# A change to a kernel

A Trainium2 kernel in Tile. Each change is traced through the code before it is run; then its result is given, and at the end why.

## The reference

~~~python
import numpy as np
def setup_inputs():
    batch, seq, hidden, n_experts, expert_hidden = 16, 512, 512, 8, 2048
    return {
        "x": np.random.randn(batch, seq, hidden).astype(np.float32),
        "router_logits": np.random.randn(batch, seq, n_experts).astype(np.float32),
        "expert_weights": np.random.randn(n_experts, hidden, expert_hidden).astype(np.float32),
    }
def reference(x: np.ndarray, router_logits: np.ndarray,
              expert_weights: np.ndarray) -> np.ndarray:
    logits_max = np.max(router_logits, axis=-1, keepdims=True)
    probs = np.exp(router_logits - logits_max)
    probs = probs / np.sum(probs, axis=-1, keepdims=True)
    batch, seq, hidden = x.shape
    n_experts = expert_weights.shape[0]
    expert_hidden = expert_weights.shape[2]
    output = np.zeros((batch, seq, expert_hidden), dtype=np.float32)
    for e in range(n_experts):
        expert_out = np.matmul(x, expert_weights[e])
        output += probs[:, :, e:e+1] * expert_out
    return output.astype(np.float32)
import numpy as _np_drawn
_drawn = setup_inputs
def setup_inputs():
    _np_drawn.random.seed(117245765)
    return _drawn()
~~~

## The kernel

This version passes the check below.

~~~python
from contextlib import ExitStack, contextmanager
from itertools import count
import concourse.bass as bass
import concourse.tile as tile
from concourse import bass_utils, mybir
from concourse.bass import ds, ts
from concourse._compat import with_exitstack
@with_exitstack
def kernel_body(
    ctx: ExitStack,
    tc: tile.TileContext,
    x: bass.AP,
    router_logits: bass.AP,
    expert_weights: bass.AP,
    out: bass.AP,
):
    nc = tc.nc
    P = 128
    f16 = mybir.dt.float16
    f32 = mybir.dt.float32
    ADD, SUB, MUL = mybir.AluOpType.add, mybir.AluOpType.subtract, mybir.AluOpType.mult
    AX = mybir.AxisListType.X
    B, S, H = x.shape
    E, _, EH = expert_weights.shape
    T = B * S
    C = H // P
    HE = E // 2
    NB = 512
    NH = EH // 2
    WARM = 13
    HQ = 256
    NHQ = T // HQ
    NI = NHQ // 2
    assert E == 8 and C == 4 and NH == 2 * NB
    x_f = x.flatten_outer_dims()
    out_f = out.flatten_outer_dims()
    dram = ctx.enter_context(tc.tile_pool(name="dram", bufs=1, space=bass.MemoryType.DRAM))
    wpool = ctx.enter_context(tc.tile_pool(name="wpool", bufs=15))
    zpool = ctx.enter_context(tc.tile_pool(name="zpool", bufs=10))
    xpool = ctx.enter_context(tc.tile_pool(name="xpool", bufs=8))
    hpool = ctx.enter_context(tc.tile_pool(name="hpool", bufs=1))
    cpool = ctx.enter_context(tc.tile_pool(name="cpool", bufs=1))
    K8 = 2 * C
    BLOCKS = ((0, 0), (1, 0), (0, 1), (1, 1))
    used = {i: -1 for i in range(15)}
    places = {}
    turn = count()
    def share(**sizes):
        order = sorted(used, key=used.get)
        for use, n in sizes.items():
            places[use], order = [order[:n], 0], order[n:]
    def h_tile(shape, dtype, use="any"):
        mine, i = places[use]
        places[use][1] = (i + 1) % len(mine)
        used[mine[i]] = next(turn)
        return hpool.tile(shape, dtype, name="h", tag=f"h{mine[i]}")
    share(any=15)
    tiny = cpool.tile([P, 1], f32, name="tiny")
    nc.vector.memset(tiny, 0.0)
    nc.scalar.activation(out=tiny, in_=tiny, func=mybir.ActivationFunctionType.Exp)
    with tc.tile_pool(name="psum0", bufs=1, space=bass.MemoryType.PSUM) as psum0:
        zero = h_tile([P, NB], f16)
        nc.vector.memset(zero, 0.0)
        every = psum0.tile([P, 8, NB], f32, name="every")
        for i in range(WARM):
            nc.tensor.matmul(every[:, i % 8, :], zero[:, 0:P], zero, start=True, stop=True)
    psum = ctx.enter_context(tc.tile_pool(name="psum", bufs=8, space=bass.MemoryType.PSUM))
    last = {}
    pinned = [True]
    def note(i):
        last[i.ins.engine] = i.ins
    def dve(i):
        note(i)
        if pinned[0]:
            tc.keep_in_program_order(i)
    def tt(o, a, b, op):
        dve(nc.vector.tensor_tensor(out=o, in0=a, in1=b, op=op))
    @contextmanager
    def behind():
        with ExitStack() as stack:
            for i in list(last.values()):
                stack.enter_context(tc.issue_after(i))
            yield
    def sp(o, i):
        note(nc.sync.dma_start(out=o, in_=i))
    def pool(o, i):
        note(nc.gpsimd.dma_start(out=o, in_=i))
    def bank():
        return psum.tile([P, NB], f32, name="ps", tag="ps")
    def mm(ps, z, w, start, stop):
        nc.tensor.matmul(ps, z, w, start=start, stop=stop, skip_group_check=True)
    stored = {}
    def new_w():
        return wpool.tile([P, K8, NB], f16, name="w", tag="w")
    def cast_w(q, kn, e, t):
        k, n = kn
        pool(t[:, ds(e * C, C), :],
             expert_weights[(q // 10 - 1) * HE + 2 * k + e, :,
                            ds((q % 10 - 1) * NH + n * NB, NB)].rearrange("(c p) n -> p c n", p=P))
    def load(what, kn, gate=True):
        t = new_w()
        if gate:
            dve(nc.vector.memset(t.rearrange("p (e c) n -> p e c n", e=2)[:, :, 0, 0:2], 0.0))
        if (what, kn) in stored:
            pool(t, stored[what, kn])
        else:
            for e in range(2):
                cast_w(what, kn, e, t)
        return t
    def store(what, kn, t):
        stored[what, kn] = d = dram.tile([P, K8, NB], f16, name=f"wd{what}_{kn[0]}{kn[1]}")
        sp(d, t)
    def inner_weights(b, t3=None):
        t1 = new_w()
        tt(t1, b[0, 1], b[0, 0], SUB)
        yield
        t2 = new_w()
        tt(t2, b[1, 1], t1, SUB)
        t4 = new_w()
        tt(t4, t2, b[1, 0], SUB)
        yield
        t3 = t3 or b[0, 1]
        tt(t3, b[1, 1], b[0, 1], SUB)
        return {1: b[0, 0], 2: b[1, 0], 3: b[1, 1], 4: t4, 5: t1, 6: t2, 7: t3}
    def softmax(lg, J):
        mx = h_tile([P, J], f32)
        dve(nc.vector.tensor_reduce(out=mx, in_=lg, axis=AX, op=mybir.AluOpType.max))
        tt(lg, lg, mx.unsqueeze(2).to_broadcast([P, J, E]), SUB)
        nc.scalar.activation(out=lg, in_=lg, func=mybir.ActivationFunctionType.Exp)
        sm = h_tile([P, J], f32)
        dve(nc.vector.tensor_reduce(out=sm, in_=lg, axis=AX, op=ADD))
        dve(nc.vector.reciprocal(out=sm, in_=sm))
        pf = h_tile([P, E, J], f32)
        tt(pf, lg.rearrange("p j e -> p e j"), sm.unsqueeze(1).to_broadcast([P, E, J]), MUL)
        return pf
    lg_f = router_logits.flatten_outer_dims()
    P2, P1, PQ = 0, HE, 2 * HE
    xs0 = new_w()
    def cast_x(j):
        pool(xs0[:, ds(j, 2), :], x_f[ds(early[j], 2 * P), :].rearrange("(j p) h -> p j h", p=P))
    early = [2 * HQ * (j // 2) + P * (j % 2) for j in range(8)]
    lg0 = []
    for t in range(2):
        lg0.append(cpool.tile([P, 4, E], f32, name=f"lg0_{t}"))
        for j in range(0, 4, 2):
            sp(lg0[t][:, ds(j, 2)], lg_f[ds(early[4 * t + j], 2 * P), :].rearrange("(j p) e -> p j e", p=P))
    cast_x(0)
    cast_x(2)
    ident = cpool.tile([P, P], f16, name="ident")
    nc.vector.memset(ident, 1.0)
    nc.gpsimd.affine_select(out=ident, in_=ident, compare_op=mybir.AluOpType.is_equal, fill=0.0, base=0,
                            pattern=[[-1, P]], channel_multiplier=1)
    b11 = {kn: new_w() for kn in BLOCKS}
    with behind():
        for kn in BLOCKS[:3]:
            for e in range(2):
                cast_w(11, kn, e, b11[kn])
    cast_x(4)
    cast_x(6)
    for e in range(2):
        cast_w(11, BLOCKS[3], e, b11[BLOCKS[3]])
    def early_p(t):
        pf = softmax(lg0[t], 4)
        ph = cpool.tile([P, HE, 4], f16, name=f"ph0_{t}")
        dve(nc.vector.tensor_copy(ph, pf[:, 0:HE]))
        return ph
    def diag(p):
        d = h_tile([P, 4, P], f16)
        tt(d, ident.unsqueeze(1).to_broadcast([P, 4, P]), p.to_broadcast([P, 4, P]), MUL)
        return d
    def evacuate(o, ps, i):
        if i % 2:
            note(nc.scalar.copy(o, ps))
        else:
            dve(nc.vector.tensor_copy(o, ps))
    z0 = [zpool.tile([P, HE, C, P], f16, name="z", tag="z") for j in range(4)]
    ph0 = [early_p(0)]
    def diag_e(e):
        return diag(ph0[0][:, e].unsqueeze(2))
    def early_z0(e, d):
        for j in range(4):
            ps = bank()
            for c in range(C):
                mm(ps[:, ds(c * P, P)], xs0[:, j, ds(c * P, P)], d[:, j], c == 0, c == C - 1)
            evacuate(z0[j][:, e], ps.rearrange("p (c t) -> p c t", c=C), j)
    z1 = [[zpool.tile([P, 2, C, HQ], f16, name="z", tag="z") for k in range(2)] for t in range(2)]
    def diag_j(j):
        return diag(ph0[1][:, :, ds(j % 4, 1)])
    def early_z1(j, d):
        for k in range(2):
            for c in range(0, C, 2):
                ps = bank()
                for i in range(2):
                    mm(ps[:, ds(i * 2 * P, 2 * P)], xs0[:, j, ds((c + i) * P, P)],
                       d[:, ds(2 * k, 2)].rearrange("p e t -> p (e t)"), i == 0, i == 1)
                evacuate(z1[j // 2 - 2][k][:, :, ds(c, 2), ds(j % 2 * P, P)],
                         ps.rearrange("p (c e t) -> p e c t", c=2, e=2), c // 2)
    R = 4
    J = HQ // R
    p_dram = dram.tile([NHQ, 3 * HE, HQ], f16, name="p_dram")
    lg_v = lg_f.rearrange("(h r j) e -> r h j e", r=R, j=J)
    lg_all = h_tile([P, J, E], f32)
    for r in range(R):
        sp(lg_all[ds(r * NHQ, NHQ)], lg_v[r])
    def softmax_of_all():
        pf = softmax(lg_all, J)
        ph = h_tile([P, 3 * HE, J], f16)
        nc.scalar.copy(ph[:, 0:HE], pf[:, HE:E])
        nc.scalar.copy(ph[:, HE:2 * HE], pf[:, 0:HE])
        tt(ph[:, 2 * HE:], pf[:, 0:HE], pf[:, HE:E], ADD)
        for r in range(R):
            sp(p_dram[:, :, ds(r * J, J)], ph[ds(r * NHQ, NHQ)])
    x_dram = {}
    x_new = []
    def load_x(h):
        xT = xpool.tile([P, C, HQ], f16, name="xT", tag="x")
        if h in x_dram:
            sp(xT, x_dram[h])
        else:
            xs = h_tile([P, HQ // P, H], f16, "xs")
            pool(xs, x_f[ds(h * HQ, HQ), :].rearrange("(j p) h -> p j h", p=P))
            for j in range(HQ // P):
                note(nc.sync.dma_start_transpose(out=xT[:, :, ds(j * P, P)], in_=xs[:, j, :]))
            x_new.append((h, xT))
        return xT
    def store_x():
        while x_new:
            h, xT = x_new.pop()
            x_dram[h] = dram.tile([P, C, HQ], f16, name=f"x_{h}")
            sp(x_dram[h], xT)
    def load_p(h, first):
        pT = xpool.tile([P, HE, HQ], f16, name="pT", tag="x")
        sp(pT, p_dram[h, ds(first, HE), :].partition_broadcast(P))
        return pT
    def mul(xT, pT, e0, ne, t0, nt):
        z = zpool.tile([P, ne, C, nt], f16, name="z", tag="z")
        tt(z, xT[:, :, ds(t0, nt)].unsqueeze(1).to_broadcast([P, ne, C, nt]),
           pT[:, ds(e0, ne), ds(t0, nt)].unsqueeze(2).to_broadcast([P, ne, C, nt]), MUL)
        return z.rearrange("p e c t -> p (e c) t")
    kept = {r: [dram.tile([2, HQ, NB], f32, name=f"kept{r}_{i}") for i in range(NI)] for r in (1, 2, 5)}
    def half(use="any"):
        return h_tile([P, NB], f32, use)
    def out_rows(i, odd, u, cols, n):
        return out_f[ds((2 * i + odd) * HQ + u * P, P), ds(cols * NH + n * NB, NB)]
    def to_kept(r, i, u, n, t):
        if r == 4:
            sp(out_rows(i, 1, u, 0, n), t)
        else:
            sp(kept[r][i][n, ds(u * P, P), :], t)
    def from_kept(r, i, u, n, use):
        t = half(use)
        sp(t, kept[r][i][n, ds(u * P, P), :])
        return t
    def sub_product(r, odd, first, w, prep, start=0, zs=None):
        for d in range(start, NI // 2):
            if zs:
                (a11, a12), (a21, a22) = zs
                zs = None
            else:
                hs = [4 * d + odd, 4 * d + 2 + odd]
                xp = [(load_x(h), load_p(h, first)) for h in hs]
                a11, a12 = (mul(*xp[0], e0, 2, 0, HQ) for e0 in (0, 2))
                a21, a22 = (mul(*xp[1], e0, 2, 0, HQ) for e0 in (0, 2))
            def new(a, b, op):
                z = zpool.tile([P, K8, HQ], f16, name="z", tag="z")
                tt(z, a, b, op)
                return z
            s1 = new(a21, a22, ADD)
            s2 = new(s1, a11, SUB)
            s4 = new(a12, s2, SUB)
            tt(a21, a11, a21, SUB)
            z = {1: a11, 2: a12, 3: s4, 4: a22, 5: s1, 6: s2, 7: a21}
            for u in range(HQ // P):
                banks = {}
                def prod(p, b, start=True):
                    if start:
                        banks[b] = bank()
                    for k in range(K8):
                        mm(banks[b], z[p][:, k, ds(u * P, P)], w[p][:, k, :], start and k == 0, k == K8 - 1)
                    return banks[b]
                def keep(ps):
                    t = half("r")
                    nc.scalar.copy(t, ps)
                    return t
                def put(t, n, a, b, op):
                    o = half("o")
                    tt(o, a, b, op)
                    to_kept(r, 2 * d + t, u, n, o)
                r1 = keep(prod(1, "x"))
                put(0, 0, prod(2, "b"), r1, ADD)
                r5 = keep(prod(5, "q"))
                r2 = keep(prod(6, "x", False))
                put(0, 1, prod(3, "q", False), r2, ADD)
                prod(7, "x", False)
                r3 = keep(banks["x"])
                put(1, 1, banks["x"], r5, ADD)
                put(1, 0, r3, prod(4, "d"), SUB)
            with behind():
                store_x()
                next(prep, None)
        for _ in prep:
            pass
    ready = {}
    def finish(g):
        try:
            while True:
                next(g)
        except StopIteration as e:
            return e.value
    ds_ = [diag_e(0), diag_e(1)]
    early_z0(0, ds_[0])
    for n in range(2):
        ps = [bank() for _ in range(4)]
        for e in range(HE):
            if n == 0 and e < HE - 1:
                if e < 2:
                    ds_.append(diag_e(e + 2))
                early_z0(e + 1, ds_[e + 1])
            for j in range(4):
                for c in range(C):
                    mm(ps[j], z0[j][:, e, c], b11[e // 2, n][:, e % 2 * C + c, :],
                       e + c == 0, e == HE - 1 and c == C - 1)
        if n == 0:
            ph0.append(early_p(1))
            ds_ = [diag_j(j) for j in range(4, 6)]
            softmax_of_all()
        for j in range(4):
            o = half()
            nc.scalar.copy(o, ps[j])
            to_kept(1, j // 2, j % 2, n, o)
        for i in range(2):
            early_z1(4 + 2 * n + i, ds_[i])
        if n == 0:
            ds_ = [diag_j(j) for j in range(6, 8)]
            with behind():
                w = finish(inner_weights(b11, new_w()))
    def weights_of_t1():
        b = {}
        for i, kn in enumerate(BLOCKS):
            b[kn] = load(12, kn)
            yield
            tt(b[kn], b[kn], b11[kn], SUB)
            store("t1", kn, b[kn])
        yield
        ready[5] = yield from inner_weights(b)
    pinned[0] = False
    share(xs=3, r=4, o=8)
    sub_product(1, 0, P1, w, weights_of_t1(), 1,
                [[z.rearrange("p e c t -> p (e c) t") for z in zz] for zz in z1])
    def weights_of_21():
        b = {}
        yield
        for kn in BLOCKS:
            b[kn] = load(21, kn)
            yield
            store(21, kn, b[kn])
        yield
        ready[2] = yield from inner_weights(b)
    sub_product(5, 1, PQ, ready[5], weights_of_21())
    def weights_of_t4():
        b = {}
        for i, kn in enumerate(BLOCKS):
            t, t2 = load(22, kn), load("t1", kn)
            if i < 3:
                b[kn] = load(21, kn)
            yield
            tt(t2, t, t2, SUB)
            store(22, kn, t)
            store("t2", kn, t2)
            if i == 3:
                b[kn] = load(21, kn)
                yield
            tt(b[kn], b[kn], t2, SUB)
        yield
        ready[4] = yield from inner_weights(b)
    share(xs=3, r=4, o=8)
    sub_product(2, 0, P2, ready[2], weights_of_t4())
    w6, w7, w3 = {}, {}, {}
    def weights_of_main():
        for kn in BLOCKS:
            t, w7[kn] = load(22, kn), load(12, kn)
            yield
            tt(w7[kn], t, w7[kn], SUB)
        for kn in BLOCKS:
            w6[kn] = load("t2", kn)
        yield
        w3.update({kn: load(22, kn, False) for kn in BLOCKS})
    share(r=4, o=11)
    sub_product(4, 1, P2, ready[4], weights_of_main())
    share(m=5, v=4, u=4, r=2)
    QUARTERS = ((0, 0), (0, 1), (1, 1), (1, 0))
    class Rows:
        def __init__(self, q):
            self.q = q
            self.xa, self.p1a = load_x(2 * q), load_p(2 * q, P1)
            self.xb, self.pqb = load_x(2 * q + 1), load_p(2 * q + 1, PQ)
            self.p1b, self.p2a = load_p(2 * q + 1, P1), load_p(2 * q, P2)
            self.z = {r: [None] * 2 for r in (1, 6, 7, 3)}
            self.m1, self.m5 = {}, {}
        def times(self, r, k, x, p):
            z = zpool.tile([P, 2, C, HQ], f16, name="z", tag="z")
            self.z[r][k] = z.rearrange("p e c t -> p (e c) t")
            tt(z, x.unsqueeze(1).to_broadcast([P, 2, C, HQ]),
               p[:, ds(2 * k, 2)].unsqueeze(2).to_broadcast([P, 2, C, HQ]), MUL)
        def less(self, r, k, a, b):
            tt(self.z[r][k], self.z[a][k], self.z[b][k], SUB)
        def a11(self, k):
            self.times(1, k, self.xa, self.p1a)
        def s2(self, k):
            self.times(6, k, self.xb, self.pqb)
            self.less(6, k, 6, 1)
        def s3(self, k):
            self.times(7, k, self.xb, self.p1b)
            self.less(7, k, 1, 7)
        def s4(self, k):
            self.times(3, k, self.xa, self.p2a)
            self.less(3, k, 3, 6)
        def inner(self):
            def part(r, k, t):
                return self.z[r][k][:, :, ds(t * P, P)]
            (a11, a12), (a21, a22) = [[part(3, k, t) for k in range(2)] for t in range(2)]
            s1, s2, s4, s3 = (part(1, k, t) for k in range(2) for t in range(2))
            tt(s1, a21, a22, ADD)
            tt(s2, s1, a11, SUB)
            tt(s4, a12, s2, SUB)
            tt(s3, a11, a21, SUB)
            return {1: a11, 2: a12, 3: s4, 4: a22, 5: s1, 6: s2, 7: s3}
        def load_kept(self, j):
            tn = QUARTERS[j]
            self.m1[tn] = from_kept(1, self.q, *tn, "m")
            self.m5[tn] = from_kept(5, self.q, *tn, "v")
        def c11(self, j):
            tn = QUARTERS[j]
            m2 = from_kept(2, self.q, *tn, "m")
            tt(m2, self.m1[tn], m2, ADD)
            self.put(0, 0, tn, m2)
        def put(self, odd, cols, tn, o, **how):
            nc.gpsimd.dma_start(out=out_rows(self.q, odd, tn[0], cols, tn[1]), in_=o, **how)
    rows = Rows(0)
    for make in (rows.a11, rows.s2, rows.s3):
        for k in range(2):
            make(k)
    for j in range(2):
        rows.load_kept(j)
        rows.c11(j)
    pinned[0] = True
    o10 = None
    sums = inner_weights(w3)
    for q in range(NI):
        following = Rows(q + 1) if q + 1 < NI else None
        def ahead(make, k, following=following):
            if following:
                getattr(following, make)(k)
        def plain(ps, r, w, tn, start):
            t, n = tn
            for k in range(2 * K8):
                mm(ps, rows.z[r][k // K8][:, k % K8, ds(t * P, P)], w[k // K8, n][:, k % K8, :],
                   start, k == 2 * K8 - 1)
        xs, vs = [], []
        if o10:
            o10()
        for j, tn in enumerate(QUARTERS):
            if j > 1:
                rows.load_kept(j)
                rows.c11(j)
            if j < 2:
                rows.s4(j)
            else:
                ahead("a11", j - 2)
            x = bank()
            nc.scalar.copy(x, rows.m1[tn])
            plain(x, 6, w6, tn, False)
            v = half("u")
            tt(v, x, rows.m5[tn], ADD)
            xs.append(x)
            vs.append(v)
        if q == 1:
            inner3 = finish(sums)
        if q:
            z3 = rows.inner()
        for j, tn in enumerate(QUARTERS):
            x, m5 = xs[j], rows.m5[tn]
            plain(x, 7, w7, tn, False)
            c21 = half("m")
            nc.scalar.copy(c21, x)
            rows.put(1, 0, tn, c21, accum_op=ADD)
            tt(m5, x, m5, ADD)
            rows.put(1, 1, tn, m5)
            if j < 2:
                ahead("s2", j)
        def early(j):
            if following:
                following.load_kept(j)
                following.c11(j)
        ahead("s3", 0)
        if q == 0:
            for j, tn in enumerate(QUARTERS):
                y = bank()
                nc.scalar.copy(y, vs[j])
                plain(y, 3, w3, tn, False)
                nc.scalar.copy(vs[j], y)
                rows.put(0, 1, tn, vs[j])
                if j < 2:
                    early(j)
                    next(sums)
            ahead("s3", 1)
            rows = following
            continue
        banks = {}
        def prod(p, b, seed=None, scale=1.0):
            if b not in banks:
                banks[b] = bank()
                if seed is not None:
                    nc.scalar.mul(banks[b], seed, scale)
            for k in range(K8):
                mm(banks[b], z3[p][:, k, :], inner3[p][:, k, :],
                   p in (1, 5) and k == 0, k == K8 - 1)
            return banks[b]
        def put(j, *args, rows=rows, vs=vs):
            tt(vs[j], *args)
            rows.put(0, 1, QUARTERS[j], vs[j])
        v00, v01, v11, v10 = vs
        x = prod(1, "x")
        r1 = half("r")
        nc.scalar.copy(r1, x)
        put(0, prod(2, "b", v00), r1, ADD)
        early(0)
        r5 = prod(5, "q")
        tt(v11, r5, v11, ADD)
        prod(6, "x")
        tt(v01, x, v01, ADD)
        early(1)
        put(1, prod(3, "q"), v01, ADD)
        prod(7, "x")
        r3 = half("r")
        nc.scalar.copy(r3, x)
        put(2, x, v11, ADD)
        ahead("s3", 1)
        d = prod(4, "d", v10, -1.0)
        def o10(put=put, r3=r3, d=d):
            put(3, r3, d, SUB)
        rows = following
    o10()
_INS = ['x', 'router_logits', 'expert_weights']
_OUTS = [((16, 512, 2048), 'float32')]
def kernel(**inputs):
    import numpy as _np
    import concourse.bacc as _bacc
    import concourse.tile as _tile
    from concourse import mybir as _mybir
    from concourse.bass_utils import run_bass_kernel_spmd as _run
    nc = _bacc.Bacc("TRN2", target_bir_lowering=False, num_devices=1)
    arrays, args = {}, []
    for name in _INS:
        a = _np.ascontiguousarray(inputs[name])
        if a.dtype.kind in "iu":
            a = a.astype(_np.int64)
        arrays[f"in_{name}_dram"] = a
        args.append(nc.dram_tensor(f"in_{name}_dram", a.shape, _mybir.dt.from_np(a.dtype), kind="ExternalInput").ap())
    for i, (shape, dtype) in enumerate(_OUTS):
        dt = _mybir.dt.from_np(_np.dtype(dtype))
        args.append(nc.dram_tensor(f"out_{i}_dram", shape, dt, kind="ExternalOutput").ap())
    with _tile.TileContext(nc) as tc:
        kernel_body(tc, *args)
    r = _run(nc, [arrays], core_ids=[0])
    got = tuple(r.results[0][f"out_{i}_dram"] for i in range(len(_OUTS)))
    return got[0]
~~~

## The check

Each version is built for the chip and then run in the instruction-level simulator with its race detector on. The run must end, and the outputs must be finite and agree with the reference within bounds. A version can fail by a data race, a semaphore race, a deadlock, NaN or inf, wrong values, a read of memory that it has not written, or a refusal by the build. The simulator fills memory that was never written with NaN and refuses most reads of bytes that still belong to an earlier tile. Tile gives a tile its slot at its first write; tiles of one tag take their slots in the order in which the code first writes them, while other ready work may be reordered; a deadlock over slots is found when the kernel is built.

## Change 1, to the kernel above

~~~diff
--- before.py
+++ after.py
@@ -73,6 +73,7 @@
         note(i)
         if pinned[0]:
             tc.keep_in_program_order(i)
+    act = dve
     def tt(o, a, b, op):
         dve(nc.vector.tensor_tensor(out=o, in0=a, in1=b, op=op))
     @contextmanager
@@ -92,11 +93,12 @@
     stored = {}
     def new_w():
         return wpool.tile([P, K8, NB], f16, name="w", tag="w")
-    def cast_w(q, kn, e, t):
+    def cast_w(q, kn, e, t, parts=1):
         k, n = kn
-        pool(t[:, ds(e * C, C), :],
-             expert_weights[(q // 10 - 1) * HE + 2 * k + e, :,
-                            ds((q % 10 - 1) * NH + n * NB, NB)].rearrange("(c p) n -> p c n", p=P))
+        for c in range(0, C, C // parts):
+            pool(t[:, ds(e * C + c, C // parts), :],
+                 expert_weights[(q // 10 - 1) * HE + 2 * k + e, ds(c * P, C * P // parts),
+                                ds((q % 10 - 1) * NH + n * NB, NB)].rearrange("(c p) n -> p c n", p=P))
     def load(what, kn, gate=True):
         t = new_w()
         if gate:
@@ -110,18 +112,24 @@
     def store(what, kn, t):
         stored[what, kn] = d = dram.tile([P, K8, NB], f16, name=f"wd{what}_{kn[0]}{kn[1]}")
         sp(d, t)
-    def inner_weights(b, t3=None):
-        t1 = new_w()
-        tt(t1, b[0, 1], b[0, 0], SUB)
-        yield
-        t2 = new_w()
-        tt(t2, b[1, 1], t1, SUB)
-        t4 = new_w()
-        tt(t4, t2, b[1, 0], SUB)
-        yield
+    def inner_sums(b, t3=None):
         t3 = t3 or b[0, 1]
-        tt(t3, b[1, 1], b[0, 1], SUB)
-        return {1: b[0, 0], 2: b[1, 0], 3: b[1, 1], 4: t4, 5: t1, 6: t2, 7: t3}
+        w = {1: b[0, 0], 2: b[1, 0], 3: b[1, 1], 7: t3}
+        def step(p, x, y):
+            if p not in w:
+                w[p] = new_w()
+            tt(w[p], x, y, SUB)
+        return w, [lambda: step(5, b[0, 1], b[0, 0]), lambda: step(6, b[1, 1], w[5]),
+                   lambda: step(4, w[6], b[1, 0]), lambda: step(7, b[1, 1], b[0, 1])]
+    def inner_weights(b):
+        w, sums = inner_sums(b)
+        sums[0]()
+        yield
+        sums[1]()
+        sums[2]()
+        yield
+        sums[3]()
+        return w
     def softmax(lg, J):
         mx = h_tile([P, J], f32)
         dve(nc.vector.tensor_reduce(out=mx, in_=lg, axis=AX, op=mybir.AluOpType.max))
@@ -154,7 +162,7 @@
     with behind():
         for kn in BLOCKS[:3]:
             for e in range(2):
-                cast_w(11, kn, e, b11[kn])
+                cast_w(11, kn, e, b11[kn], 2 if kn == (0, 0) and e == 0 else 1)
     cast_x(4)
     cast_x(6)
     for e in range(2):
@@ -170,7 +178,7 @@
         return d
     def evacuate(o, ps, i):
         if i % 2:
-            note(nc.scalar.copy(o, ps))
+            act(nc.scalar.copy(o, ps))
         else:
             dve(nc.vector.tensor_copy(o, ps))
     z0 = [zpool.tile([P, HE, C, P], f16, name="z", tag="z") for j in range(4)]
@@ -186,15 +194,14 @@
     z1 = [[zpool.tile([P, 2, C, HQ], f16, name="z", tag="z") for k in range(2)] for t in range(2)]
     def diag_j(j):
         return diag(ph0[1][:, :, ds(j % 4, 1)])
-    def early_z1(j, d):
-        for k in range(2):
-            for c in range(0, C, 2):
-                ps = bank()
-                for i in range(2):
-                    mm(ps[:, ds(i * 2 * P, 2 * P)], xs0[:, j, ds((c + i) * P, P)],
-                       d[:, ds(2 * k, 2)].rearrange("p e t -> p (e t)"), i == 0, i == 1)
-                evacuate(z1[j // 2 - 2][k][:, :, ds(c, 2), ds(j % 2 * P, P)],
-                         ps.rearrange("p (c e t) -> p e c t", c=2, e=2), c // 2)
+    def early_z1(j, k, d):
+        for c in range(0, C, 2):
+            ps = bank()
+            for i in range(2):
+                mm(ps[:, ds(i * 2 * P, 2 * P)], xs0[:, j, ds((c + i) * P, P)],
+                   d[:, ds(2 * k, 2)].rearrange("p e t -> p (e t)"), i == 0, i == 1)
+            evacuate(z1[j // 2 - 2][k][:, :, ds(c, 2), ds(j % 2 * P, P)],
+                     ps.rearrange("p (c e t) -> p e c t", c=2, e=2), c // 2)
     R = 4
     J = HQ // R
     p_dram = dram.tile([NHQ, 3 * HE, HQ], f16, name="p_dram")
@@ -251,7 +258,7 @@
         t = half(use)
         sp(t, kept[r][i][n, ds(u * P, P), :])
         return t
-    def sub_product(r, odd, first, w, prep, start=0, zs=None):
+    def sub_product(r, odd, first, w, prep, start=0, zs=None, rest=()):
         for d in range(start, NI // 2):
             if zs:
                 (a11, a12), (a21, a22) = zs
@@ -269,6 +276,9 @@
             s2 = new(s1, a11, SUB)
             s4 = new(a12, s2, SUB)
             tt(a21, a11, a21, SUB)
+            for make in rest:
+                make()
+            rest = ()
             z = {1: a11, 2: a12, 3: s4, 4: a22, 5: s1, 6: s2, 7: a21}
             for u in range(HQ // P):
                 banks = {}
@@ -316,24 +326,26 @@
                 if e < 2:
                     ds_.append(diag_e(e + 2))
                 early_z0(e + 1, ds_[e + 1])
-            for j in range(4):
-                for c in range(C):
+            for c in range(C):
+                for j in range(4):
                     mm(ps[j], z0[j][:, e, c], b11[e // 2, n][:, e % 2 * C + c, :],
                        e + c == 0, e == HE - 1 and c == C - 1)
+            if n == 1:
+                for j, k in pieces[(0, 2, 5, 8)[e]:(2, 5, 8, 8)[e]]:
+                    early_z1(j, k, ds_[j - 4])
+                if e == 1:
+                    sums[0]()
+        for j in range(4):
+            o = half()
+            act(nc.scalar.copy(o, ps[j]))
+            to_kept(1, j // 2, j % 2, n, o)
         if n == 0:
             ph0.append(early_p(1))
-            ds_ = [diag_j(j) for j in range(4, 6)]
+            ds_ = [diag_j(j) for j in range(4, 8)]
             softmax_of_all()
-        for j in range(4):
-            o = half()
-            nc.scalar.copy(o, ps[j])
-            to_kept(1, j // 2, j % 2, n, o)
-        for i in range(2):
-            early_z1(4 + 2 * n + i, ds_[i])
-        if n == 0:
-            ds_ = [diag_j(j) for j in range(6, 8)]
-            with behind():
-                w = finish(inner_weights(b11, new_w()))
+            pieces = [(j, k) for j in range(4, 8) for k in range(2)]
+            w, sums = inner_sums(b11, new_w())
+    sums[1]()
     def weights_of_t1():
         b = {}
         for i, kn in enumerate(BLOCKS):
@@ -346,7 +358,7 @@
     pinned[0] = False
     share(xs=3, r=4, o=8)
     sub_product(1, 0, P1, w, weights_of_t1(), 1,
-                [[z.rearrange("p e c t -> p (e c) t") for z in zz] for zz in z1])
+                [[z.rearrange("p e c t -> p (e c) t") for z in zz] for zz in z1], (sums[3], sums[2]))
     def weights_of_21():
         b = {}
         yield
@@ -435,7 +447,8 @@
             tt(m2, self.m1[tn], m2, ADD)
             self.put(0, 0, tn, m2)
         def put(self, odd, cols, tn, o, **how):
-            nc.gpsimd.dma_start(out=out_rows(self.q, odd, tn[0], cols, tn[1]), in_=o, **how)
+            queue = nc.sync if self.q == NI - 1 and not how else nc.gpsimd
+            queue.dma_start(out=out_rows(self.q, odd, tn[0], cols, tn[1]), in_=o, **how)
     rows = Rows(0)
     for make in (rows.a11, rows.s2, rows.s3):
         for k in range(2):
@@ -462,13 +475,14 @@
         for j, tn in enumerate(QUARTERS):
             if j > 1:
                 rows.load_kept(j)
+            if j > 1 or q == 1:
                 rows.c11(j)
             if j < 2:
                 rows.s4(j)
             else:
                 ahead("a11", j - 2)
             x = bank()
-            nc.scalar.copy(x, rows.m1[tn])
+            act(nc.scalar.copy(x, rows.m1[tn]))
             plain(x, 6, w6, tn, False)
             v = half("u")
             tt(v, x, rows.m5[tn], ADD)
@@ -482,7 +496,7 @@
             x, m5 = xs[j], rows.m5[tn]
             plain(x, 7, w7, tn, False)
             c21 = half("m")
-            nc.scalar.copy(c21, x)
+            act(nc.scalar.copy(c21, x))
             rows.put(1, 0, tn, c21, accum_op=ADD)
             tt(m5, x, m5, ADD)
             rows.put(1, 1, tn, m5)
@@ -491,14 +505,15 @@
         def early(j):
             if following:
                 following.load_kept(j)
-                following.c11(j)
+                if q:
+                    following.c11(j)
         ahead("s3", 0)
         if q == 0:
             for j, tn in enumerate(QUARTERS):
                 y = bank()
-                nc.scalar.copy(y, vs[j])
+                act(nc.scalar.copy(y, vs[j]))
                 plain(y, 3, w3, tn, False)
-                nc.scalar.copy(vs[j], y)
+                act(nc.scalar.copy(vs[j], y))
                 rows.put(0, 1, tn, vs[j])
                 if j < 2:
                     early(j)
@@ -511,7 +526,7 @@
             if b not in banks:
                 banks[b] = bank()
                 if seed is not None:
-                    nc.scalar.mul(banks[b], seed, scale)
+                    act(nc.scalar.mul(banks[b], seed, scale))
             for k in range(K8):
                 mm(banks[b], z3[p][:, k, :], inner3[p][:, k, :],
                    p in (1, 5) and k == 0, k == K8 - 1)
@@ -522,7 +537,7 @@
         v00, v01, v11, v10 = vs
         x = prod(1, "x")
         r1 = half("r")
-        nc.scalar.copy(r1, x)
+        act(nc.scalar.copy(r1, x))
         put(0, prod(2, "b", v00), r1, ADD)
         early(0)
         r5 = prod(5, "q")
@@ -533,7 +548,7 @@
         put(1, prod(3, "q"), v01, ADD)
         prod(7, "x")
         r3 = half("r")
-        nc.scalar.copy(r3, x)
+        act(nc.scalar.copy(r3, x))
         put(2, x, v11, ADD)
         ahead("s3", 1)
         d = prod(4, "d", v10, -1.0)
~~~

### Trace

1. The diff, hunk by hunk.
- `act = dve` pins ScalarE copies.
- `cast_w` gains `parts`, which splits a DMA over c.
- `inner_sums` splits `inner_weights` into four steps (tag `w`).
- b11[0,0], e=0, is cast in two parts.
- `evacuate` uses `act`.
- `early_z1` takes one k (tag `ps`, tiles z1).
- `sub_product` gets `rest`.
- The first phase swaps the c and j loops, puts the z1 pieces into n=1, moves the four `half()` output tiles ahead of `early_p(1)`, and builds all four `diag_j` before `softmax_of_all()` (tags h0..h14).
- Plain `put` of the last q goes to `nc.sync`.
- `c11` of q=1 moves from `early` into the q=1 loop (tag group m).
- The remaining copies become `act`.

2. `cast_w` with parts=2: `range(0, 4, 2)` gives c=0 and c=2. The destination is t[:, 0:2] and then t[:, 2:4]. The source rows are `ds(0, 256)` and `ds(256, 256)`, each becoming [128, 2, 512]. All four chunks are written. With parts=1 the row slice is `ds(0, 512)`, as before. This closes.

3. `inner_sums`: does any step read a sum before it exists? `step(6, b[1, 1], w[5])` evaluates w[5] when the lambda runs, after `sums[0]()`. `step(4, w[6], ...)` runs after `sums[1]()`. In the first use w[7] is the fresh t3, written by `sums[3]` in `rest`. In `inner_weights` w[7] is b[0,1], overwritten only in the last step, after step 5 has read it. The product loop `for u` uses p=4 and p=7 after `for make in rest`, so both are written, and `rest = ()` stops a repeat at d=2. Tag `w` holds xs0, four b11 and four sums, 9 of 15 slots. This closes.

4. The c/j swap: for each ps[j] the start flag is `e + c == 0` and the stop flag is at e=3, c=3. The four groups sit in four separate banks, so no start clears another group's bits; the Trainium skill (PSUM) puts the clear at bank by quadrant. In n=1 four `ps` banks stay open and the z1 pieces rotate through the other four, each evacuated at once. Pieces [0:2], [2:5], [5:8], [8:8] cover all eight pairs (j, k). This closes for values.

5. Tags h0..h14 each have one slot (`hpool` has bufs=1), and `share(any=15)` hands them out in a ring. The calls are counted in program order:
- `zero` h0.
- `early_p(0)`: mx h1, sm h2, pf h3.
- `lg_all` h4, written by four `sp` DMAs.
- `diag_e(0)` h5, `diag_e(1)` h6.
- n=0, e=0: `diag_e(2)` h7; e=1: `diag_e(3)` h8; e=2 adds none.
- The four `o = half()`, now before the softmax: h9, h10, h11, h12.
- `early_p(1)`: mx h13, sm h14, pf h0.
- `diag_j(4)` h1, `diag_j(5)` h2, `diag_j(6)` h3, `diag_j(7)` h4.

6. Does `diag_j(7)` on h4 meet a live tile? The holder of h4 is `lg_all`. Its readers are in `softmax_of_all()`: `pf = softmax(lg_all, J)`, with the max reduce, the in-place subtract, the Exp, the sum reduce and the multiply. The new lines are `ds_ = [diag_j(j) for j in range(4, 8)]` and then `softmax_of_all()`. All readers of `lg_all` therefore come after the write of `diag_j(7)` in the code.

7. Can the scheduler run the softmax first, so that h4 comes free? `diag` writes through `tt`, which calls `dve`, and `pinned[0]` stays True until after this phase. `tc.keep_in_program_order(i)` holds the VectorE instruction of `diag_j(7)` ahead of the `tensor_reduce` on `lg_all`, also issued through `dve`. The diag write needs h4, h4 is released only after every accessor of `lg_all`, and the first of those on VectorE is pinned behind the diag write. That is a closed cycle that no timing can open.

8. Is the count consistent with the passing order? There, `early_p(1)` took h9, h10, h11, `diag_j(4)` and `diag_j(5)` took h12 and h13, and the softmax took mx h14, sm h0, pf h1, ph h2. The halves then took h3 and h4, the latter after `lg_all` had been read. So h4 was first reused behind its last reader. With the halves moved ahead and two more diags, the ring reaches h4 four h tiles before the end of the readers' own allocations, and the order is broken.

9. Remaining places, briefly. Group m has five slots. For q=1 the order is m1_0, m1_1, then c21 tiles only in the q loops' own positions, then m2_0, m2_1, m1_2, m2_2; each reused slot belongs to a tile whose reads precede it in the code. All four `c11` still run for q=1 through `if j > 1 or q == 1`.

10. Correction to step 9: the m order of q=0 is also interleaved, since the c21 tiles of q=0 are allocated before `early(0)`. They have their last access in the preceding `put` DMAs, so they do not hold up a later tile in a cycle.

11. The `nc.sync` put of the last q writes rows and columns that differ from the accumulated part, odd=1, cols=0, which stays on `nc.gpsimd` because `how` is set. DMA from SBUF to DRAM on that queue is legal. The `act` calls pin their own copies on ScalarE, and in the first phase the copies of ps[j] come after the matmuls that fill them. This closes.

12. Weighing: the cycle on h4 between `diag_j(7)` and the pinned `softmax_of_all()` holds on every schedule and is met while Tile allots slots at build time. Nothing else examined fails. The forecast is a deadlock over slots.

Verdict before the run: it deadlocks (chance of passing: 4 in 100).

### Result

The version deadlocked.

~~~text
DeadlockException: Deadlock detected!
Tile h_1142 (needed by I-1143, InstDMACopy from kernel.py::88) is waiting for a slot of tag 'h14' of pool 'hpool' (bufs=1); all of that tag's slots are held by h_749.
Tile h_1149 (needed by I-1150, InstDMACopy from kernel.py::88) is waiting for a slot of tag 'h0' of pool 'hpool' (bufs=1); all of that tag's slots are held by h_942.
Tile h_399 (needed by I-400, InstTensorTensor from kernel.py::78) is waiting for a slot of tag 'h4' of pool 'hpool' (bufs=1); all of that tag's slots are held by h_145.
Tile h_1342 (needed by I-1343, InstDMACopy from kernel.py::88) is waiting for a slot of tag 'h13' of pool 'hpool' (bufs=1); all of that tag's slots are held by h_949.
Tile ps_471 (needed by I-472, InstMatmult from kernel.py::92) is waiting for a slot of tag 'ps' (without tag= or offset=, a tile's tag is its name) of pool 'psum' (bufs=8); all of that tag's slots are held by ps_419, ps_420, ps_421, ps_422, ps_439, ps_443, ps_447, ps_451.
If the tiles on a line above must be live at the same time, raise bufs= for their tag or give some of them another tag.
  line 578, in kernel: with _tile.TileContext(nc) as tc:
~~~

## Trying a fix

Steps 6 and 7 found this fault. The line for tag 'h4' is their cycle: h_399, written by an InstTensorTensor, is the tile of `diag_j(7)`, and h_145 is `lg_all`. The repair must place every reader of `lg_all` before the next tile on h4.

~~~diff
--- before.py
+++ after.py
@@ -342,6 +342,6 @@
         if n == 0:
             ph0.append(early_p(1))
+            softmax_of_all()
             ds_ = [diag_j(j) for j in range(4, 8)]
-            softmax_of_all()
             pieces = [(j, k) for j in range(4, 8) for k in range(2)]
             w, sums = inner_sums(b11, new_w())
~~~

The full softmax now takes h1 to h4, and its `ph` lands on h4 after `pf`, the last reader of `lg_all`. The four diagonals take h5 to h8, whose holders `diag_e` were read by the end of n=0. The ring total stays the same, so later `share` groups keep their slots. The remaining risk is a fault in the later phases that this one hid; the recounted m, u, v and r groups reuse slots only behind earlier reads. Chance of passing: 88 in 100.

The patched version passed the check.

The pass confirms that softmax first breaks the cycle, and shows no second fault behind it. No hunk was tested alone, and the patched version was not run on a chip. The patch cures the fault for the check. It gives up the order of `diag_j` ahead of the softmax on VectorE. Placing the readers first is likely not the only possible repair, as the "must" above suggests.

## Why change 1 failed

A one-slot tag is free again only when every accessor of its tile is done. The wait closes into a cycle when one of those accessors is pinned behind the new tile's first write. The rule comes from the pinned calls in the code and from the message.

Before the change, the first tile to reuse the slot of `lg_all` was an output `half()`, written in the code after `softmax_of_all()`. Its copy was also an unpinned `nc.scalar.copy`.

The other lines of the message are likely downstream; ps_471, for one, waits for evacuations pinned behind the blocked diag. They all went with the one cycle.

On a chip. The build stops while the instructions are being ordered, so no program exists and nothing reaches a chip.

The trace in hindsight. The forecast of a deadlock was right, and steps 5 to 7 decided it.

Step 1 is false in "The remaining copies become `act`": the copies into `ph` in `softmax_of_all()` and the one in `keep` stay plain `nc.scalar.copy`.

Step 8 is false where it says "four h tiles before the end of the readers' own allocations": the allocations up to the last reader of `lg_all` are mx h5, sm h6 and pf h7, three; the fourth, `ph` h8, does not read it.

Step 9 misplaces the c21 tiles in "m1_0, m1_1, then c21 tiles only in the q loops' own positions": none lies between m1_1 and m2_0, since those of q=0 come before m1_0, as step 10 partly corrects.

The doubts closed in steps 2 to 4 and 9 to 11 concern code that the patched version also has, so its pass settles them for the simulator, all hunks together.

To carry over. When a change moves or adds allocations in a ring of one-slot tags, recount the ring up to each long-lived tile. Check that no access to the tile that holds a reused slot is pinned behind the new tile's first write, or depends on an instruction that is.
